# A change to a kernel

A Trainium2 kernel in raw Bass. Each change is traced through the code before it is run; then its result is given, and at the end why.

## The inputs

From the reference program:

~~~python
D_MODEL = 1024
BATCH = 1
SEQ = 512
DEPTH = 1
CHUNK = 128
RET_HEADS = 4
RET_DK = 128
RET_DV = 256
RET_QK_W = RET_HEADS * RET_DK
RET_V_W = RET_HEADS * RET_DV
SGU_GROUPS = 4
SGU_W = 1024
SGU_GW = SGU_W // SGU_GROUPS
D_FF = 2816
CONV_W = 3
ROPE_BASE = 10000.0
EPS = 1e-6
IN_SPLITS = (RET_QK_W, RET_QK_W, RET_V_W, RET_V_W, SGU_W, SGU_W, D_MODEL, D_MODEL)
IN_W = sum(IN_SPLITS)
HEAD_DIM = 64
A_HEADS = 8
A_KV_HEADS = 2
IDX_HEADS = 8
IDX_DIM = 64
TOPK_MAX = 256
B_HEADS = 8
B_KV_HEADS = 2
WINDOW = 128
Q_BLOCK = 128
D_FF_2 = 4 * D_MODEL
ROPE_THETA = 10000.0
RMS_EPS = 1e-6
LN_EPS = 1e-6
A_Q = A_HEADS * HEAD_DIM
A_KV = A_KV_HEADS * HEAD_DIM
IDX_Q = IDX_HEADS * IDX_DIM
B_Q = B_HEADS * HEAD_DIM
B_KV = B_KV_HEADS * HEAD_DIM
SPLIT_SIZES = (A_Q, A_KV, A_KV, IDX_Q, IDX_DIM, IDX_HEADS, B_Q, B_KV, B_KV, D_MODEL, D_MODEL)
D_IN = sum(SPLIT_SIZES)
_drawn_inputs = setup_inputs
def setup_inputs(seed=0):
    out = dict(first_inputs(seed))
    for name, value in second_inputs(seed + 1).items():
        if name != "x":
            out[name + "_2"] = value
    return out
def setup_inputs(seed=0):
    import zlib
    import numpy as np
    out = dict(_drawn_inputs(seed))
    spreads = {}
    factors = {'sgu_ln_b': 3.733,
     'b_spatial': 4.121,
     'conv_b': 3.042,
     'attn_norm_w_2': 8.0,
     'idx_k_norm_w_2': 8.0,
     'idx_k_norm_b_2': 8.0,
     'sinks_2': 41.012,
     'mlp_norm_w_2': 4.093,
     'final_norm_w_2': 8.05}
    for name, (base, spread) in spreads.items():
        noise = np.random.default_rng([zlib.crc32(name.encode()), seed]).standard_normal(out[name].shape)
        drawn = base * np.exp(spread * noise) if base else spread * noise
        out[name] = __import__('jax').numpy.asarray(drawn.astype(out[name].dtype))
    for name, factor in factors.items():
        out[name] = (out[name] * factor).astype(out[name].dtype)
    return out
~~~

## The kernel

This version passes the check below. Parts that the changes do not touch are left out, as marked.

~~~python
import concourse.bass as bass
from concourse import mybir
from contextlib import ExitStack
P = 128
D = 1024
S = 512
NT = S // P
KT = D // P
RET_H, RET_DK, RET_DV = 4, 128, 256
SGU_G = 4
FF = 2816
FB = FF // P
FF2 = 4096
HD = 64
HEADS, KV_HEADS = 8, 2
TOPK = min(256, S // 4)
EPS = 1e-6
NEG = -1.0e30
LOWEST = -3.0e38
STRIP = (2 * NT - 1) * P
IN1_G = 2 * RET_H * RET_DK + RET_H * RET_DV
IN1_U = IN1_G + RET_H * RET_DV
IN1_SV = IN1_U + D
IN1_AR = IN1_SV + D
IN1_AS = IN1_AR + D
IN2_AK = 512
IN2_IQ2 = 1024
IN2_BQ = 1352
IN2_BK = 1864
IN2_GA = 2120
IN2_GB = 3144
IB_W = IN2_BQ - IN2_IQ2
PAIRS = 2 * NT * HEADS
TILE = [0, 1, 2, 3, 3, 2, 1, 0]
HEAD = [0, 4, 1, 5, 2, 6, 3, 7]
GA_IN = 6
GA_PARTS = 4 * (KT - GA_IN)
PARTS = [1 + 2 * n for n in range(GA_PARTS)] + [23 + n * 11 // 13 for n in range(13)] + [34, 34, 35]
A_T_AT = [2, 3, 4, 5, 6]
def part_of(n):
    if n < GA_PARTS:
        return 0, GA_IN + n // 4, n % 4, 4
    n -= GA_PARTS
    return 1, n // 2, n % 2, 2
def attention_steps():
    steps = []
    for p in range(PAIRS // 2 + 4):
        step = []
        for kind, back in (("logits", 0), ("probs_T", 2), ("values", 3)):
            if 0 <= p - back < PAIRS // 2:
                step += [(kind, 2 * (p - back)), (kind, 2 * (p - back) + 1)]
        if p > 4 and p % 4 == 3:
            step.append(("out_T", p // 4 - 1))
        step += [("a_T", n) for n, at in enumerate(A_T_AT) if at == p]
        step += [("part", n) for n, at in enumerate(PARTS) if at == p]
        steps.append(step)
    return steps
def in_order(rank):
    return [e for step in ATTENTION for e in sorted(step, key=rank)]
def has_ticket(kind, n):
    if kind == "part":
        return part_of(n)[2] == part_of(n)[3] - 1
    return kind != "values"
ATTENTION = attention_steps()
EVENTS = [e for step in ATTENTION for e in step]
ACT_EVENTS = in_order(lambda e: 0 if e[0] == "probs_T" else 1)
DVE_EVENTS = in_order(lambda e: {"logits": 2 * (e[1] % 2), "probs_T": 1}.get(e[0], 3))
TICKETED = [e for e in EVENTS if has_ticket(*e)]
RETENTION = [("scores", 0), ("scores", 1), ("values", 0), ("scores", 2), ("values", 1),
             ("scores", 3), ("values", 2), ("values", 3)]
TICKETS = [("h1", 8), ("conv_cols", 1), ("spatial_T", 1), ("qkvg", 24), ("qk_T", 8), ("ret", 24), ("sv", 8),
           ("u", 8), ("o_T", 8), ("mix", 8), ("a_ret", 8), ("y_ret", 8), ("a_sgu", 8), ("y_sgu", 8),
           ("out1", 8), ("h2", 8), ("up1", 2 * FB), ("down1", 8), ("h3", 8),
           ("kv_iq", 4), ("iq_ik", 4), ("b_q", 4), ("b_kv_0", 2), ("i_T", 5), ("b_kv_1", 2),
           ("index1", 8), ("g_b_0", 1), ("index2", 8), ("g_b_1", 1), ("index3", 8), ("g_b_2", 1), ("b_T", 5),
           ("g_b_3", 5), ("a_q", 4), ("g_a", GA_IN), ("attention", len(TICKETED)), ("y_a", 8),
           ("out2", 8), ("h4", 8),
           ("up2_0", 16), ("down2_0", 8), ("up2_1", 16), ("down2_1", 8)]
UNITS = [("qkvg", 12), ("sv", 4), ("u", 4), ("a_ret", 4), ("y_ret", 4), ("a_sgu", 4), ("y_sgu", 4),
         ("out1", 4), ("up1", FB), ("down1", FB // 2), ("kv_iq", 2), ("iq_ik", 2), ("b_q", 2),
         ("b_kv", 1), ("g_b", 4), ("a_q", 2), ("g_a", 4), ("y_b", 2), ("y_a", 2), ("out2", 4),
         ("up2_0", 8), ("down2_0", 8), ("up2_1", 8), ("down2_1", 8)]
def starts(parts):
    at, out = 0, {}
    for name, n in parts:
        out[name] = at
        at += n
    return out, at
T0, N_TICKETS = starts(TICKETS)
ROTATING, COLUMN_BANK, VALUES_BANK = 5, 5, 6
def banks():
    out, rotating = [], 0
    for t in range(N_TICKETS):
        n = t - T0["attention"]
        if not 0 <= n < len(TICKETED):
            out.append(t % 8)
        elif TICKETED[n][0] == "part":
            out.append(COLUMN_BANK)
        else:
            out.append(rotating % ROTATING)
            rotating += 1
    return out
BANK = banks()
TURN = [BANK[:t].count(BANK[t]) for t in range(N_TICKETS)]
U0, N_UNITS = starts(UNITS)
WARM = 12
UNIT = 2048
GIVEN = [0, *range(U0["out1"], N_UNITS)]
JOINT = {phase: U0[phase] + n - 2 for phase, n in (("out1", 4), ("down1", FB // 2), ("out2", 4), ("down2_1", 8))}
NEXT = {"out1": "up1", "down1": "kv_iq", "out2": "up2_0"}
def slot_tables():
    slot, free = {u: u % 2 for u in range(N_UNITS)}, {u: u for u in range(N_UNITS)}
    for phase, u in JOINT.items():
        slot[u], slot[u + 1] = (phase, 0), u % 2
        free[u], free[u + 1] = u - 1, u
        if phase in NEXT:
            slot[u + 2], slot[u + 3] = (u + 1) % 2, (phase, 1)
            free[u + 2], free[u + 3], free[u + 4] = u + 1, u + 1, u + 3
    return slot, free
SLOT, FREE = slot_tables()
def hi_count(u):
    return sum((v in GIVEN) == (u in GIVEN) for v in range(u + 1))
def event(kind, n):
    return T0["attention"] + TICKETED.index((kind, n))
def column_ticket(which, c):
    return event("part", next(n for n in range(len(PARTS)) if part_of(n)[:2] == (which, c) and has_ticket("part", n)))
B_KV = [T0["b_kv_0"], T0["b_kv_0"] + 1, T0["b_kv_1"], T0["b_kv_1"] + 1]
G_B = [T0["g_b_0"], T0["g_b_1"], T0["g_b_2"]] + [T0["g_b_3"] + n for n in range(5)]
G_A = [T0["g_a"] + c for c in range(GA_IN)] + [column_ticket(0, c) for c in range(GA_IN, KT)]
Y_B = [column_ticket(1, c) for c in range(KT)]
OTB_AT = 40
HI_AT = {1: U0["y_b"], GA_PARTS + 1: U0["y_b"] + 1, GA_PARTS + 9: U0["y_a"]}
def completion_order():
    order = list(range(N_TICKETS))
    for phase, h in (("out1", "h2"), ("down1", "h3"), ("out2", "h4")):
        o, h, k = T0[phase], T0[h], T0["kv_iq"]
        after = [o, o + 1, o + 2, o + 3, o + 4, h, h + 1, o + 5, o + 6, h + 2, h + 3, o + 7]
        if phase == "down1":
            after += [k, h + 4, h + 5, k + 1, h + 6, h + 7, k + 2, k + 3]
        for n, t in enumerate(after):
            order[t] = o + n
    return order
ORDER = completion_order()
class Count:
    def __init__(self, engine, sem):
        self.engine, self.sem, self.n = engine, sem, 0
    def up(self, instruction):
        instruction.then_inc(self.sem, 1)
        self.n += 1
    def wait(self):
        if self.n:
            self.engine.wait_ge(self.sem, self.n)
    def take(self, n=1):
        self.n += n
        self.engine.wait_ge(self.sem, self.n)
def two_blocks(nc: bass.Bass, a, out: bass.AP):
    f32 = mybir.dt.float32
    f32r = mybir.dt.float32r
    ALU = mybir.AluOpType
    ACT = mybir.ActivationFunctionType
    ctx = ExitStack()
    with ctx:
        BASE = (nc.sbuf_base + 31) // 32 * 32
        KB = 1024
        def at(name, shape, offset, dt=f32):
            return nc.alloc_sbuf_tensor_at(name, shape, dt, offset=int(BASE + offset))
        x = at("x", [P, NT, D], 0)
        hT_hi = at("hT_hi", [P, KT, S], 16 * KB, f32r)
        hT_lo = at("hT_lo", [P, KT, S], 32 * KB, f32r)
# ... lines 170 to 182 left out
        A = small0 + 3776 + 832
# ... lines 184 to 272 left out
        def slot_of(u):
            s = SLOT[u]
            return (w_hi[:, s, :], w_lo[:, s, :]) if s in (0, 1) else [tile[:, :] for tile in spare[s]]
        ps = ctx.enter_context(nc.psum_tensor("ps", [P, 8, S], f32))
        def sem(name):
            return ctx.enter_context(nc.semaphore(name))
# ... lines 279 to 286 left out
        unit_started = sem("unit_started")
        psum_ready = sem("psum_ready")
# ... lines 289 to 334 left out
        stored = sem("stored")
        def bank(t):
            return ps[:, BANK[t], :]
        def await_psum(engine, t, i=0):
            engine.wait_ge(psum_ready, i * 8 + (ORDER[t] + 1))
        def await_evacuated(engine, t, i=0):
            engine.wait_ge(evacuated[BANK[t]], i + (TURN[t] + 1))
        block = ctx.enter_context(nc.Block())
        @block.sync
        def _(sp):
            def load(u, src, k, i=0, per=0):
                if u >= 2 or per:
                    sp.wait_ge(unit_split, i * (2 * per) + 2 * (u - 1))
                if len(src.shape) == 4:
                    dst = raw[:, u % 2, :].rearrange("p (k h n) -> p k h n", k=k, h=2)
                    parts = [(dst[:, :, h, :], src[:, :, h, :]) for h in range(2)]
                else:
                    dst = raw[:, u % 2, 0:k * src.shape[2]].rearrange("p (k n) -> p k n", k=k)
                    parts = [(dst[:, h:h + k // 2, :], src[:, h:h + k // 2, :]) for h in (0, k // 2)]
                for part, of in parts:
                    sp.dma_start(part, of).then_inc(raw_loaded[u % 2], 16)
            def load_x(t):
                sp.dma_start(x[:, t, :], a["x"][0, t * P:(t + 1) * P, :]).then_inc(x_loaded[t], 16)
# ... lines 358 to 360 left out
            sp.dma_start(ident[:, :], a["ident"]).then_inc(ident_loaded, 16)
            def rows(name):
                return a[name].rearrange("(k p) n -> p k n", p=P)
            def wide(name, c, n=512):
                w = rows(name)
                return [w[:, h * 4:h * 4 + 4, c:c + n] for h in range(2)]
# ... lines 367 to 390 left out
            def narrow(phase, name, c, n=4):
                for j in range(n):
                    load(U0[phase] + j, rows(name)[:, :, c + j * 256:c + j * 256 + 256], KT)
# ... lines 394 to 398 left out
            def long(phase, name, n, row0=0):
                w = rows(name)
                with sp.Fori(0, n // 2) as i:
                    for j in range(2):
                        load(U0[phase] + j, w[:, bass.ds(i * 4 + (row0 + 2 * j), 2), :], 2, i, 2)
                if n % 2:
                    load(U0[phase] + n - 1, w[:, row0 + 2 * n - 2:row0 + 2 * n, :], 2)
# ... lines 406 to 412 left out
            def load_wide2(phase, c, n=512):
                for h, src in enumerate(wide("w_in2", c, n)):
                    load(U0[phase] + h, src, 4)
# ... lines 416 to 438 left out
        def _(pool):
            def split(u, i=0, first=False, n=UNIT):
                s = u % 2
                hi, lo = slot_of(u)
                given = u in GIVEN
                if not given:
                    pool.wait_ge(raw_loaded[s], i * 32 + 32 * (u // 2 + 1))
                    if u >= 2:
                        pool.wait_ge(unit_started, i * 2 + FREE[u])
                    nc.gpsimd.tensor_tensor(hi[:, 0:n], raw[:, s, 0:n], zero.broadcast_to([P, n]),
                                            ALU.add).then_inc(unit_hi, 1)
# ... lines 450 to 458 left out
            def split_all(u, end):
                if u % 2:
                    split(u)
                    u += 1
                with pool.Fori(0, (end - u) // 2) as i:
                    for s in range(2):
                        split(u + s, i)
                if (end - u) % 2:
                    split(end - 1)
# ... lines 468 to 484 left out
        def _(pe):
            h_in = Count(pe, h_made)
            def claim(t, i=0):
                if TURN[t]:
                    pe.wait_ge(evacuated[BANK[t]], i + TURN[t])
            def three(dst, a_hi, a_lo, b_hi, b_lo, start, stop):
                first = nc.tensor.matmul(dst, a_hi, b_hi, start=start, stop=False)
                nc.tensor.matmul(dst, a_hi, b_lo, start=False, stop=False)
                return first, nc.tensor.matmul(dst, a_lo, b_hi, start=False, stop=stop)
            def weights(u, k, n, i=0, per=0, wait=True):
                if wait:
                    pe.wait_ge(unit_split, i * (2 * per) + 2 * (u + 1))
                pair = slot_of(u + per)
                return [w[:, 0:k * n].rearrange("p (k n) -> p k n", k=k) for w in pair]
            def first_two_T(u, t, phase):
                for half in range(2):
                    for tt in (2 * half, 2 * half + 1):
                        await_h(phase, tt)
                    tok = slice(half * S // 2, (half + 1) * S // 2)
                    for c in range(4):
                        hi, lo = weights(u + c // 2, KT, 256, wait=half == 0 and c % 2 == 0)
                        if half == 0:
                            if c % 2:
                                h_transposes(phase, 2 + c // 2)
                            claim(t + c)
                        cc = slice(c % 2 * P, (c % 2 + 1) * P)
                        for kk in range(KT):
                            first, last = three(ps[:, BANK[t + c], tok], hi[:, kk, cc], lo[:, kk, cc],
                                                hT_hi[:, kk, tok], hT_lo[:, kk, tok], kk == 0, kk == KT - 1)
                            if half == 0 and c % 2 == 0 and kk == 0:
                                first.then_inc(unit_started, 1)
                        if half == 1:
                            last.then_inc(psum_ready, 1)
            def column(u, t, k, n, c, r_hi, r_lo, i=0, per=0, ready=None):
                hi, lo = weights(u, k, n, i, per, wait=c == 0)
                claim(t, i)
                for kk in range(k):
                    if ready:
                        ready(kk)
                    cc = slice(c * P, (c + 1) * P)
                    first, last = three(bank(t), hi[:, kk, cc], lo[:, kk, cc], r_hi[:, kk, :],
                                        r_lo[:, kk, :], kk == 0, kk == k - 1)
                    if c == 0 and kk == 0:
                        first.then_inc(unit_started, 1)
                last.then_inc(psum_ready, 1)
            def unit_T(u, t, k, n, r_hi, r_lo, i=0, per=0, ready=None):
                for c in range(n // P):
                    column(u, t + c, k, n, c, r_hi, r_lo, i, per, None if c else ready)
            def unit_N(u, t, k, n, k0, start, stop, i=0, per=0, after=None, tiles=range(NT)):
                for tt in tiles:
                    if after:
                        for next_ in ((0, 1), (2,), (3,), ())[tt]:
                            h_transposes(after, next_)
                            if after == "h1" and next_ == NT - 1:
                                table_transposes()
                            if next_ == (1 if after == "h1" else 0):
                                keep_warm(T0[after] + 2 * next_ + 2, WARM)
                        await_h(after, tt)
                    if tt == tiles[0]:
                        hi, lo = weights(u, k, n, i, per, wait=tt == 0)
                    if start:
                        claim(t + tt, i)
                    tok = slice(tt * P, (tt + 1) * P)
                    for kk in range(k):
                        first, last = three(ps[:, BANK[t + tt], 0:n], hT_hi[:, k0 + kk, tok],
                                            hT_lo[:, k0 + kk, tok], hi[:, kk, :], lo[:, kk, :],
                                            start and kk == 0, stop and kk == k - 1)
                        if tt == 0 and kk == 0:
                            first.then_inc(unit_started, 1)
                    if stop:
                        last.then_inc(psum_ready, 1)
            def unit_L(u, t, k0, l_hi, l_lo, start, stop, ready):
                hi, lo = weights(u, 2, D)
                for kk in range(2):
                    ready(k0 + kk)
                for tt in range(NT):
                    tok = slice(tt * P, (tt + 1) * P)
                    for half in range(2):
                        if start:
                            claim(t + 2 * tt + half)
                        for kk in range(2):
                            cc = slice(half * 512, half * 512 + 512)
                            first, last = three(bank(t + 2 * tt + half), l_hi[:, k0 + kk, tok],
                                                l_lo[:, k0 + kk, tok], hi[:, kk, cc], lo[:, kk, cc],
                                                start and kk == 0, stop and kk == 1)
                            if tt == 0 and half == 0 and kk == 0:
                                first.then_inc(unit_started, 1)
                        if stop:
                            last.then_inc(psum_ready, 1)
            def last_two_L(u, t, k0, l_hi, l_lo, ready, phase):
                both = [weights(u + j, 2, D, wait=j == 1) for j in range(2)]
                for kk in range(4):
                    ready(k0 + kk)
                for tt in range(NT):
                    tok = slice(tt * P, (tt + 1) * P)
                    for half in range(2):
                        cc = slice(half * 512, half * 512 + 512)
                        for kk in range(4):
                            hi, lo = both[kk // 2]
                            first, last = three(bank(t + 2 * tt + half), l_hi[:, k0 + kk, tok], l_lo[:, k0 + kk, tok],
                                                hi[:, kk % 2, cc], lo[:, kk % 2, cc], False, kk == 3)
                            if tt == 0 and half == 0 and kk % 2 == 0:
                                first.then_inc(unit_started, 1)
                        last.then_inc(psum_ready, 1)
                        if phase and half == 0 and tt >= 2:
                            h_transposes(phase, tt - 2)
            def long(phase, n, l_hi, l_lo, ready, after=None):
                for j in range(n - 2):
                    unit_L(U0[phase] + j, T0[phase], 2 * j, l_hi, l_lo, j == 0, False, ready)
                if phase in JOINT:
                    last_two_L(U0[phase] + n - 2, T0[phase], 2 * n - 4, l_hi, l_lo, ready, after)
                else:
                    for j in range(n - 2, n):
                        unit_L(U0[phase] + j, T0[phase], 2 * j, l_hi, l_lo, False, j == n - 1, ready)
            def transposes(t, blocks, width=P):
                claim(t)
                for n, src in enumerate(blocks):
                    k = src.shape[0]
                    last = nc.tensor.transpose(ps[:, BANK[t], n * width:n * width + width], src, ident[0:k, 0:k])
                last.then_inc(psum_ready, 1)
            def h_transposes(phase, tt):
                h_in.take()
                for half in range(2):
                    transposes(T0[phase] + 2 * tt + half,
                               [h_rows[:, 4 * half + n, tt * P:(tt + 1) * P] for n in range(4)])
            def keep_warm(t, n):
                claim(t)
                for _ in range(n):
                    nc.tensor.transpose(bank(t)[:, 0:P], ident[:, :], ident[:, :])
            def await_h(phase, tt):
                for half in range(2):
                    await_evacuated(pe, T0[phase] + 2 * tt + half)
            def narrow(phase, r_hi, r_lo, ready=None):
                for j in range(4):
                    unit_T(U0[phase] + j, T0[phase] + 2 * j, KT, 256, r_hi, r_lo, ready=ready if j == 0 else None)
            def wide(phase, n=512, after=None):
                for h in range(2):
                    unit_N(U0[phase] + h, T0[phase], 4, n, 4 * h, h == 0, h == 1, after=None if h else after)
            def table_transposes():
                pe.wait_ge(tables_loaded, 16 * 9)
                transposes(T0["conv_cols"], [conv_rows[:, n, :] for n in range(4)], 2 * FB)
                transposes(T0["spatial_T"], [spatial[:, g, :] for g in range(SGU_G)])
            pe.wait_ge(ident_loaded, 16)
            for b in range(2):
                for h in range(2):
                    unit_N(U0["qkvg"] + 2 * b + h, T0["qkvg"] + 4 * b, 4, 512, 4 * h, h == 0, h == 1,
                           after=None if b or h else "h1")
            with pe.Fori(1, 3) as i:
                for b in range(2):
                    for h in range(2):
                        unit_N(U0["qkvg"] + 2 * b + h, T0["qkvg"] + 4 * b, 4, 512, 4 * h, h == 0, h == 1, i, 4)
            for tt in range(NT):
                for w in range(2):
                    pe.wait_ge(qk_rotated, 4 * w + tt + 1)
                    transposes(T0["qk_T"] + 2 * tt + w, [qk[:, w, tt, h * P:(h + 1) * P] for h in range(RET_H)])
            for t in range(T0["qk_T"], T0["qk_T"] + 8):
# ... lines 641 to 643 left out
            for kind, h in RETENTION:
                if kind == "scores":
                    for mb in range(NT):
                        claim(t)
                        nc.tensor.matmul(bank(t), kT[:, h, mb * P:(mb + 1) * P], qT[:, h, :],
                                         start=True, stop=True).then_inc(psum_ready, 1)
                        held[h, mb] = t
                        t += 1
                else:
                    for mb in range(NT):
                        await_evacuated(pe, held[h, mb])
                    for pair in range(2):
                        claim(t)
                        for nn in range(2):
                            n0 = (2 * pair + nn) * P
                            for mb in range(NT):
                                last = nc.tensor.matmul(ps[:, BANK[t], nn * 256:nn * 256 + 256],
                                                        sT[:, h % 2, mb, n0:n0 + P],
                                                        v[:, mb, h * RET_DV:(h + 1) * RET_DV],
                                                        start=mb == 0, stop=mb == NT - 1)
                        last.then_inc(psum_ready, 1)
                        t += 1
            for b in range(2):
# ... lines 667 to 675 left out
            for c in range(KT):
                t = T0["mix"] + c
                claim(t)
                for n in range(NT):
                    last = nc.tensor.matmul(ps[:, BANK[t], n * P:(n + 1) * P], sv[:, n, c * P:(c + 1) * P],
                                            spatial_T[:, c // 2, :], start=True, stop=True)
                last.then_inc(psum_ready, 1)
            narrow("a_ret", hT_hi, hT_lo)
            for tt in range(NT):
                await_h("o_T", tt)
            narrow("y_ret", oT_hi, oT_lo)
            narrow("a_sgu", hT_hi, hT_lo)
            narrow("y_sgu", yT_hi, yT_lo, ready=lambda k: pe.wait_ge(lo_made, k + 1))
            long("out1", 4, mT_hi, mT_lo, ready=lambda k: pe.wait_ge(lo_made, KT + k + 1), after="h2")
            t, u = T0["up1"], U0["up1"]
            first_two_T(u, t, "h2")
            for j in range(2, 4):
                unit_T(u + j, t + 2 * j, KT, 256, hT_hi, hT_lo)
            with pe.Fori(1, FB // 4) as i:
                for j in range(4):
                    unit_T(u + j, t + 2 * j, KT, 256, hT_hi, hT_lo, i, 4)
            for j in range(FB // 4 * 4, FB):
                unit_T(u + j, t + 2 * j, KT, 256, hT_hi, hT_lo)
            long("down1", FB // 2, f_hi, f_lo, ready=lambda k: pe.wait_ge(f_made, k + 1),
                 after="h3")
            def head_pairs(src, tt, t):
                transposes(t, [src[:, tt, r * P:(r + 1) * P] for r in range(4)])
            def await_tickets(base, n):
                for t in range(base, base + n):
                    await_evacuated(pe, t)
            def index_scores(tt):
                n = (tt + 1) * P
                for h in range(HEADS):
                    t = T0[f"index{tt}"] + h
                    claim(t)
                    r = slice(HD * (h % 2), HD * (h % 2) + HD)
                    nc.tensor.matmul(ps[:, BANK[t], 0:n], qT_a[r, h // 2, tt * P:(tt + 1) * P], kT_a[r, 0:n],
                                     start=True, stop=True).then_inc(psum_ready, 1)
            def gb_column(c):
                column(U0["g_b"] + c // 2, G_B[c], KT, 256, c % 2, hT_hi, hT_lo)
            both = []
            for tt in range(NT):
                await_h("h3", tt)
                if tt == 0:
                    both = [weights(U0["kv_iq"] + h, 4, 512) for h in range(2)]
                t = T0["kv_iq"] + tt
                claim(t)
                tok = slice(tt * P, (tt + 1) * P)
                for kk in range(KT):
                    hi, lo = both[kk // 4]
                    first, last = three(bank(t), hT_hi[:, kk, tok], hT_lo[:, kk, tok], hi[:, kk % 4, :],
                                        lo[:, kk % 4, :], kk == 0, kk == KT - 1)
                    if tt == 0 and kk % 4 == 0:
                        first.then_inc(unit_started, 1)
                last.then_inc(psum_ready, 1)
                if tt < 2:
                    h_transposes("h3", tt + 2)
            wide("iq_ik", IB_W)
            wide("b_q")
            unit_N(U0["b_kv"], B_KV[0], KT, 256, 0, True, True, tiles=range(2))
            for tt in range(NT):
                pe.wait_ge(i_rotated, 3 * tt + 3)
                transposes(T0["i_T"] + tt, [kn[:, tt, 256:384], kn[:, tt, 384:512], ib[:, tt, 0:P], ib[:, tt, P:2 * P]])
            transposes(T0["i_T"] + 4, [ik2[:, tt, :, :].rearrange("p a d -> p (a d)") for tt in range(NT)])
            unit_N(U0["b_kv"], B_KV[2] - 2, KT, 256, 0, True, True, tiles=range(2, NT))
            await_tickets(T0["i_T"], 5)
            index_scores(1)
            gb_column(0)
            index_scores(2)
            gb_column(1)
            index_scores(3)
            gb_column(2)
            for tt in range(NT):
                pe.wait_ge(b_rotated, 2 * tt + 2)
                head_pairs(qn, tt, T0["b_T"] + tt)
            transposes(T0["b_T"] + 4, [bkv[:, tt, 0:P] for tt in range(NT)])
            for c in range(3, KT):
                gb_column(c)
            wide("a_q")
            for j in range(GA_IN // 2):
                unit_T(U0["g_a"] + j, T0["g_a"] + 2 * j, KT, 256, hT_hi, hT_lo)
            def column_part(n):
                which, c, part, parts = part_of(n)
                if which == 0:
                    u, t, k, width, cc, r_hi, r_lo = U0["g_a"] + c // 2, G_A[c], KT, 256, c % 2, hT_hi, hT_lo
                else:
                    u, t, k, width, cc, r_hi, r_lo = U0["y_b"] + c // 4, Y_B[c], 4, 512, c % 4, oTb_hi, oTb_lo
                if part == 0:
                    if which == 1 and c == 0:
                        pe.wait_ge(lo_made, 2 * KT + NT)
                    claim(t)
                hi, lo = weights(u, k, width, wait=part == 0 and cc == 0)
                col = slice(cc * P, (cc + 1) * P)
                for kk in range(k * part // parts, k * (part + 1) // parts):
                    first, last = three(bank(t), hi[:, kk, col], lo[:, kk, col], r_hi[:, kk, :], r_lo[:, kk, :],
                                        kk == 0, kk == k - 1)
                    if cc == 0 and kk == 0:
                        first.then_inc(unit_started, 1)
                if part == parts - 1:
                    last.then_inc(psum_ready, 1)
            def swa_value(kb, g):
                return bkv[:, kb, P + g * HD:P + (g + 1) * HD]
            def dsa_value(kb, g):
                return kn[:, kb, P + g * HD:P + (g + 1) * HD]
            await_tickets(T0["b_T"], 5)
            for kind, s in EVENTS:
                if kind == "part":
                    column_part(s)
                    continue
                if kind == "a_T":
                    t = event("a_T", s)
                    if s < NT:
                        pe.wait_ge(a_rotated, 2 * s + 2)
                        head_pairs(qn, s, t)
                    else:
                        transposes(t, [kn[:, tt, 0:P] for tt in range(NT)])
                    continue
                if kind == "out_T":
                    t = event("out_T", s)
                    pe.wait_ge(o2_made, s + 1)
                    transposes(t, [o2[:, s % 2, n * P:(n + 1) * P] for n in range(4)])
                    continue
                turn, h = s // HEADS, HEAD[s % HEADS]
                branch, tt = turn // NT, TILE[turn]
                k0 = 0 if branch else max(tt - 1, 0)
                nk = tt + 1 - k0
                if kind == "logits":
                    t = event("logits", s)
                    q, k = (qT_a, kT_a) if branch else (qT_b, kT_b)
                    if branch and s == NT * HEADS:
                        for n in range(5):
                            await_evacuated(pe, event("a_T", n))
                    claim(t)
                    r = slice(HD * (h // 4), HD * (h // 4) + HD)
                    nc.tensor.matmul(ps[:, BANK[t], 0:nk * P], q[r, h % 4, tt * P:(tt + 1) * P],
                                     k[r, k0 * P:(tt + 1) * P], start=True, stop=True).then_inc(psum_ready, 1)
                elif kind == "probs_T":
                    pe.wait_ge(probs_made, s + 1)
                    transposes(event("probs_T", s), [probs[:, s % 4, n * P:(n + 1) * P] for n in range(nk)])
                else:
                    value = dsa_value if branch else swa_value
                    b = VALUES_BANK + turn % 2
                    if s % HEADS == 0 and turn < 2:
                        await_evacuated(pe, max(t for t in range(T0["attention"]) if BANK[t] == b))
                    elif s % HEADS == 0:
                        pe.wait_ge(o2_made, turn - 1)
                    await_evacuated(pe, event("probs_T", s))
                    for n in range(nk):
                        last = nc.tensor.matmul(ps[:, b, h * HD:(h + 1) * HD], probs_T[:, s % 4, n * P:(n + 1) * P],
                                                value(k0 + n, h // 4), start=n == 0, stop=n == nk - 1)
                    last.then_inc(values_made, 1)
            for turn in range(NT, 2 * NT):
                await_evacuated(pe, event("out_T", turn))
            for j in range(2):
                unit_T(U0["y_a"] + j, T0["y_a"] + 4 * j, 4, 512, oTa_hi, oTa_lo)
            long("out2", 4, m2_hi, m2_lo, ready=lambda k: pe.wait_ge(lo_made, 2 * KT + NT + k + 1), after="h4")
            for half in range(2):
                t, u = T0[f"up2_{half}"], U0[f"up2_{half}"]
# ... lines 834 to 837 left out
                long(f"down2_{half}", 8, f2_hi, f2_lo,
                     ready=lambda k, half=half: pe.wait_ge(f2_made, 16 * half + k + 1))
        FIRST_STEPS = [("B", 0), ("B", 1), ("C", 0), ("C", 1), ("B", 2), ("B", 3), ("C", 2), ("C", 3)]
        STEPS = [("A", 0), ("B", 0), ("A", 1), ("C", 0), ("B", 1), ("A", 2), ("C", 1), ("B", 2),
                 ("A", 3), ("C", 2), ("B", 3), ("C", 3)]
        def steps(kind):
            return FIRST_STEPS if kind == "none" else STEPS
        @block.scalar
        def _(act):
# ... lines 847 to 851 left out
            def evacuate(t, dst, func, src=None):
                await_psum(act, t)
                nc.scalar.activation(dst, bank(t) if src is None else src, func).then_inc(evacuated[BANK[t]], 1)
            def give_hi(u, i=0, per=0, started=False, n=UNIT):
                s = u % 2
                act.wait_ge(raw_loaded[s], i * (16 * per) + 32 * (u // 2 + 1))
                if started:
                    act.wait_ge(unit_started, FREE[u])
                nc.scalar.activation(slot_of(u)[0][:, 0:n], raw[:, s, 0:n], ACT.Copy).then_inc(hi_given, 1)
            def load_gain(n, src):
                act.dma_start(gain[:, n, :], src.partition_broadcast(P)).then_inc(gains_loaded, 16)
# ... lines 863 to 907 left out
            def decay_exp(h):
                act.wait_ge(decay_arg, h + 1)
                nc.scalar.activation(decay[:, h % 2, :], decay[:, h % 2, :], ACT.Exp).then_inc(decay_made, 1)
# ... lines 911 to 1005 left out
            boundary("norm", T0["down1"], T0["h3"])
            for n, name in enumerate(("ik_norm_w", "ik_norm_b")):
                act.dma_start(ik_gain[:, n, :], a[name].partition_broadcast(P)).then_inc(ik_gain_loaded, 16)
            def evacuate_pairs(t, dst):
                evacuate(t, dst.rearrange("p (r g d) -> p g r d", r=4, g=2), ACT.Copy,
                         bank(t).rearrange("p (g r d) -> p g r d", g=2, r=4))
            def evacuate_T(base, dst):
                for tt in range(NT):
                    evacuate(base + tt, dst[:, :, tt * P:(tt + 1) * P], ACT.Copy,
                             bank(base + tt).rearrange("p (r n) -> p r n", r=4))
            def index_positive(tt):
                n = (tt + 1) * P
                for h in range(HEADS):
                    s = (tt - 1) * HEADS + h
                    t = T0[f"index{tt}"] + h
                    await_psum(act, t)
                    if s >= HEADS:
                        act.wait_ge(hot, 2 * KT + s - HEADS + 1)
                    nc.scalar.activation(relu[:, h, 0:n], ps[:, BANK[t], 0:n],
                                         ACT.Relu).then_inc(evacuated[BANK[t]], 1)
            def evacuate_bkv(tt):
                evacuate(B_KV[tt], bkv[:, tt, :], ACT.Copy, ps[:, BANK[B_KV[tt]], 0:2 * P])
            def gate_b(c):
                evacuate(G_B[c], sig_b[:, c, :], ACT.Sigmoid)
# ... lines 1030 to 1033 left out
            give_hi(U0["b_q"], started=True)
            for tt in range(NT):
                t = T0["iq_ik"] + tt
                evacuate(t, ib[:, tt, :], ACT.Copy, ps[:, BANK[t], 0:IB_W])
            give_hi(U0["b_q"] + 1, started=True)
            act.wait_ge(ik_stats, NT)
            nc.scalar.activation(ik_stat[:, 40:44], ik_stat[:, 25:33:2], ACT.Sqrt, bias=eps).then_inc(ik_rms, 1)
            give_hi(U0["b_kv"], started=True)
            for tt in range(NT):
                evacuate_pairs(T0["b_q"] + tt, qn[:, tt, :])
            give_hi(U0["g_b"], started=True)
            evacuate_bkv(0)
            evacuate_bkv(1)
            evacuate_T(T0["i_T"], qT_a)
            evacuate(T0["i_T"] + 4, kT_a[:, :], ACT.Copy)
            evacuate_bkv(2)
            evacuate_bkv(3)
            index_positive(1)
            give_hi(U0["g_b"] + 1, started=True)
            gate_b(0)
            index_positive(2)
            gate_b(1)
            index_positive(3)
            give_hi(U0["g_b"] + 2, started=True)
            gate_b(2)
            evacuate_T(T0["b_T"], qT_b)
            evacuate(T0["b_T"] + 4, kT_b[:, :], ACT.Copy)
            gate_b(3)
            give_hi(U0["g_b"] + 3, started=True)
            gate_b(4)
            gate_b(5)
            give_hi(U0["a_q"], started=True)
            gate_b(6)
            gate_b(7)
            give_hi(U0["a_q"] + 1, started=True)
            give_hi(U0["g_a"], started=True)
            for tt in range(NT):
                evacuate_pairs(T0["a_q"] + tt, qn[:, tt, :])
            give_hi(U0["g_a"] + 1, started=True)
            act.wait_ge(hot, 2 * KT + (NT - 1) * HEADS)
            for c in range(GA_IN):
                evacuate(G_A[c], sig_a[:, c, :], ACT.Sigmoid)
                if c % 2 and c < GA_IN - 1:
                    give_hi(U0["g_a"] + c // 2 + 2, started=True)
            for kind, s in ACT_EVENTS:
                if kind == "logits":
                    turn, h = s // HEADS, HEAD[s % HEADS]
                    nk = TILE[turn] + 1 if turn >= NT else min(TILE[turn] + 1, 2)
                    if s % HEADS == 0 and turn >= 2:
                        act.wait_ge(o2_made, turn - 1)
                    await_evacuated(act, event("logits", s))
                    nc.scalar.activation(probs[:, s % 4, 0:nk * P], probs[:, s % 4, 0:nk * P], ACT.Exp,
                                         bias=nm[:, turn % 2, h:h + 1], scale=-1.0,
                                         accum_out=rs[:, turn % 2, h:h + 1]).then_inc(probs_made, 1)
                    if s % HEADS == HEADS - 1 and turn < NT:
                        act.wait_ge(sinks_arg, turn + 1)
                        nc.scalar.activation(sink_e[:, turn % 2, :], sink_e[:, turn % 2, :],
                                             ACT.Exp).then_inc(sinks_exp, 1)
                    k = s - OTB_AT
                    if k == 0:
                        await_evacuated(act, event("out_T", NT - 1))
                    if 0 <= k < NT:
                        hi_out.up(nc.scalar.activation(oTb_hi[:, k, :], oTb[:, k, :], ACT.Copy))
                elif kind == "probs_T" and s % 2:
                    turn = s // HEADS
                    nk = TILE[turn] + 1 if turn >= NT else min(TILE[turn] + 1, 2)
                    t = event("probs_T", s)
                    if s >= 4:
                        act.wait_ge(values_made, s - 3)
                    evacuate(t, probs_T[:, s % 4, 0:nk * P], ACT.Copy, ps[:, BANK[t], 0:nk * P])
                elif kind == "out_T":
                    t = event("out_T", s)
                    view = bank(t).rearrange("p (k n) -> p k n", k=4)
                    tok = slice(TILE[s] * P, (TILE[s] + 1) * P)
                    if s < NT:
                        evacuate(t, oTb[:, :, tok], ACT.Copy, view)
                    else:
                        await_psum(act, t)
                        hi_out.up(nc.scalar.activation(oTa_hi[:, :, tok], view, ACT.Copy))
                elif kind == "a_T":
                    t = event("a_T", s)
                    if s < NT:
                        evacuate(t, qT_a[:, :, s * P:(s + 1) * P], ACT.Copy, bank(t).rearrange("p (r n) -> p r n", r=4))
                    else:
                        evacuate(t, kT_a[:, :], ACT.Copy)
                elif kind == "part":
                    which, c, part, parts = part_of(s)
                    if which == 0 and part == parts - 1:
                        evacuate(G_A[c], sig_a[:, c, :], ACT.Copy)
                    if s in HI_AT:
                        give_hi(HI_AT[s], started=True)
            nc.scalar.activation(sig_a[:, GA_IN:KT, :], sig_a[:, GA_IN:KT, :], ACT.Sigmoid).then_inc(sigmoids_made, 1)
            give_hi(U0["y_a"] + 1, started=True)
            await_evacuated(act, event("logits", PAIRS - 1))
# ... lines 1128 to 1130 left out
            for c in range(KT):
# ... lines 1132 to 1136 left out
                hi_out.up(nc.scalar.activation(m2_hi[:, c, :], sig_a[:, c, :], ACT.Copy))
            for u in range(JOINT["out2"], U0["up2_0"] + 2):
                give_hi(u, started=True)
            boundary("plain", T0["out2"], T0["h4"])
# ... lines 1141 to 1158 left out
        def _(dve):
# ... lines 1160 to 1165 left out
            V = nc.vector
            def boundary(kind, tin, tout, post, pre):
                for which, tt in steps(kind):
                    c = 2 * tt + (which == "B")
                    tok = slice(tt * P, (tt + 1) * P)
                    if which == "A" and kind == "norm":
# ... lines 1172 to 1183 left out
                        row = x[:, tt, :].rearrange("p (k n) -> p k n", k=KT)
                        V.tensor_tensor(row, row, h_added[:, :, tok], ALU.add).then_inc(x_added, 1)
                    elif which == "A" and kind == "plain":
                        for half in range(2):
                            t = tin + 2 * tt + half
                            cc = slice(half * 512, half * 512 + 512)
                            await_psum(dve, t)
                            V.tensor_tensor(x[:, tt, cc], bank(t), x[:, tt, cc], ALU.add).then_inc(evacuated[BANK[t]], 1)
                    elif which == "B":
                        rms_in.take()
# ... lines 1194 to 1211 left out
                    elif which == "C" and tout is not None:
                        for half in range(2):
# ... lines 1214 to 1216 left out
                            V.tensor_tensor(hT_lo[dst], bank(t).rearrange("p (k n) -> p k n", k=4),
                                            hT_hi[dst].bitcast(f32), ALU.subtract).then_inc(evacuated[BANK[t]], 1)
            def low(u, n=UNIT):
                hi, lo = slot_of(u)
                dve.wait_ge(hi_given, hi_count(u))
                for c in (slice(0, n // 2), slice(n // 2, n)):
                    V.tensor_tensor(lo[:, c], raw[:, u % 2, c], hi[:, c].bitcast(f32),
                                    ALU.subtract).then_inc(unit_split, 1)
# ... lines 1225 to 1255 left out
            def rope(src, dst, heads, half, table, tt, tmp, tile_of, count):
# ... lines 1257 to 1268 left out
                else:
                    last.then_inc(evacuated[BANK[tile_of]], 1)
                    await_evacuated(dve, tile_of)
                step.wait()
# ... lines 1273 to 1278 left out
            def decay_args(h):
                if h:
                    dve.wait_ge(decay_arg, h)
                step.up(V.tensor_scalar(decay[:, h % 2, :], distance[:, :], 0.0, lg[:, h:h + 1], ALU.max, ALU.mult))
                step.up(V.tensor_scalar(decay[:, 2, :], distance[:, :], 0.0, gm[0][:, 4 + h:5 + h], ALU.min, ALU.mult))
                step.wait()
                V.tensor_tensor(decay[:, h % 2, :], decay[:, h % 2, :], decay[:, 2, :], ALU.add).then_inc(decay_arg, 1)
# ... lines 1286 to 1354 left out
            def y_low(c):
                hi_in.take()
                lo_out.up(V.tensor_tensor(yT_lo[:, c, :], uT[:, c, :], yT_hi[:, c, :].bitcast(f32), ALU.subtract))
# ... lines 1358 to 1371 left out
            def gate(t, gates, g_ticket, c):
                await_psum(dve, t)
                await_evacuated(dve, g_ticket)
                V.tensor_tensor(gates[:, c, :], bank(t), gates[:, c, :], ALU.mult).then_inc(evacuated[BANK[t]], 1)
            def gate_and_merge(base, gates, other, merged, g_tickets, hi, lo, other_tickets, late=None):
                def low(c):
                    hi_in.take()
                    lo_out.up(V.tensor_tensor(lo[:, c, :], merged[:, c, :], hi[:, c, :].bitcast(f32), ALU.subtract))
# ... lines 1380 to 1389 left out
            def columns(phase):
                return [T0[phase] + c for c in range(KT)]
# ... lines 1392 to 1521 left out
            for kind, s in DVE_EVENTS:
                turn, h = s // HEADS, HEAD[s % HEADS]
                if kind == "logits":
# ... lines 1525 to 1534 left out
                    V.tensor_tensor_reduce(out=probs[:, s % 4, 0:nk * P], in0=ps[:, BANK[t], 0:nk * P], in1=added,
                                           scale=-(HD ** -0.5), scalar=least, op0=ALU.add, op1=ALU.min,
                                           accum_out=nm[:, turn % 2, h:h + 1]).then_inc(evacuated[BANK[t]], 1)
                    if s % HEADS == HEADS - 1 and not branch:
                        await_evacuated(dve, t)
                        V.tensor_tensor(sink_e[:, turn % 2, :], nm[:, turn % 2, :], sink, ALU.add).then_inc(sinks_arg, 1)
                    k = s - OTB_AT - 1
                    if 0 <= k < NT:
# ... lines 1543 to 1552 left out
                elif kind == "values" and s % HEADS == HEADS - 1:
                    b = turn % 2
                    if turn < NT:
                        dve.wait_ge(sinks_exp, turn + 1)
                        dve.wait_ge(probs_made, s + 1)
                        step.up(V.tensor_tensor(rs[:, b, :], rs[:, b, :], sink_e[:, b, :], ALU.add))
# ... lines 1559 to 1561 left out
                    if turn >= 2:
                        await_psum(dve, event("out_T", turn - 2))
                    dve.wait_ge(values_made, s + 1)
                    step.wait()
                    V.tensor_tensor(o2[:, b, :].rearrange("p (h d) -> p h d", h=HEADS),
                                    ps[:, VALUES_BANK + b, :].rearrange("p (h d) -> p h d", h=HEADS),
                                    ri[:, b, :, None].broadcast_to([P, HEADS, HD]), ALU.mult).then_inc(o2_made, 1)
                elif kind == "out_T" and s >= NT:
                    t = event("out_T", s)
# ... lines 1571 to 1582 left out
            for half in range(2):
                with dve.Fori(0, 2) as i:
                    for j in range(8):
                        t = T0[f"up2_{half}"] + j
                        await_psum(dve, t, i)
                        if j:
                            dve.wait_ge(f2_made, i * 8 + (16 * half + j))
                        V.tensor_scalar(f2_t[:, j % 4, :], bank(t), 0.0, None, ALU.max).then_inc(evacuated[BANK[t]], 1)
                        dve.wait_ge(f2_hi_made, i * 8 + (16 * half + j + 1))
                        at_ = bass.ds(i * 8 + j, 1)
# ... lines 1593 to 1602 left out
_INS = {"x": "x", "g_pre_mix": "g_pre_mix", "w_in": "w_in", "ret_decay_logit": "ret_decay_logit",
# ... lines 1604 to 1611 left out
_LAYERED = {"attn_norm", "w_in2", "ik_norm_w", "ik_norm_b", "w_branch_a", "w_branch_b", "w_out2",
            "mlp_norm", "w_up2", "w_down2"}
def _tables(np):
    def rope(half):
        inv = (1.0 / (10000.0 ** (np.arange(half, dtype=np.float64) / half))).astype(np.float32)
        ang = np.arange(S, dtype=np.float32)[:, None] * inv[None, :]
        c, s = np.cos(ang.astype(np.float64)), np.sin(ang.astype(np.float64))
        t = np.stack([c, -s, s], axis=1).astype(np.float32)
        return np.ascontiguousarray(t.reshape(NT, P, 3, half).transpose(1, 0, 2, 3))
    q, k = np.arange(P)[:, None], np.arange(P)[None, :]
    band = np.concatenate([np.where(k > q, 0.0, NEG), np.where(k <= q, 0.0, NEG)], axis=1)
    distance = np.arange(STRIP)[None, :] - (NT - 1) * P - np.arange(P)[:, None]
    return {"rope1": rope(RET_DK // 2), "rope2": rope(HD // 2), "band": band.astype(np.float32),
            "distance": distance.astype(np.float32), "ident": np.eye(P, dtype=np.float32)}
def kernel(**inputs):
# ... lines 1627 to 1632 left out
    def declare(name, array):
        arrays[f"in_{name}"] = array
        a[name] = nc.dram_tensor(f"in_{name}", array.shape, _mybir.dt.from_np(array.dtype),
                                 kind="ExternalInput").ap()
# ... lines 1637 to 1642 left out
    out = nc.dram_tensor("out", (1, S, D), _mybir.dt.float32, kind="ExternalOutput").ap()
# ... lines 1644 to 1647 left out
~~~

## The check

Each version is built for the chip and then run in the instruction-level simulator with its race detector on. The run must end, and the outputs must be finite and agree with the reference within bounds. A version can fail by a data race, a semaphore race, a deadlock, NaN or inf, wrong values, a read of memory that it has not written, or a refusal by the build. The simulator fills memory that was never written with NaN and refuses most reads of bytes that still belong to an earlier tile. The race detector takes semaphore waits and drains, with what follows from them, as order. Queue order serves between TensorE's matmuls and transposes, except in the row-tile case below; on another engine it does not order a compute instruction's write after an earlier compute instruction's read, whatever the distance. It also counts as data races, when nothing orders them, two engines on one PSUM bank and 32-partition quadrant, reads included; two matmuls from different row tiles of one tiling mode into one bank and quadrant; and two Pool instructions in which different Q7 cores both read or both write the same 16 partitions, the cores being counted from each operand's start partition. A wait on an engine's compute instruction covers its earlier compute instructions. Most reads of SBUF or PSUM bytes last written under another tensor's name are refused, padding included.

## Change 1, to the kernel above

~~~diff
--- before.py
+++ after.py
@@ -571,6 +571,30 @@
                                 first.then_inc(unit_started, 1)
                         if stop:
                             last.then_inc(psum_ready, 1)
+            def unit_rows(u, t, k0, l_hi, l_lo, start, stop, ready):
+                hi, lo = weights(u, 2, D)
+                for kk in range(2):
+                    ready(k0 + kk)
+                for tt in range(NT):
+                    tok = slice(tt * P, (tt + 1) * P)
+                    if start:
+                        claim(t + 2 * tt)
+                        claim(t + 2 * tt + 1)
+                    for kk in range(2):
+                        for n, (left_, right) in enumerate(((l_hi, hi), (l_hi, lo), (l_lo, hi))):
+                            for turn in range(2):
+                                for rows in range(2):
+                                    half = (rows + turn) % 2
+                                    r = slice(rows * HD, (rows + 1) * HD)
+                                    last = nc.tensor.matmul(
+                                        bank(t + 2 * tt + half), left_[r, k0 + kk, tok],
+                                        right[r, kk, half * 512:half * 512 + 512],
+                                        start=start and kk == 0 and n == 0 and turn == 0,
+                                        stop=stop and kk == 1 and n == 2 and turn == 1)
+                                    if tt == 0 and kk == 0 and n == 0 and turn == 0 and rows == 0:
+                                        last.then_inc(unit_started, 1)
+                                    if stop and kk == 1 and n == 2 and turn == 1:
+                                        last.then_inc(psum_ready, 1)
             def last_two_L(u, t, k0, l_hi, l_lo, ready, phase):
                 both = [weights(u + j, 2, D, wait=j == 1) for j in range(2)]
                 for kk in range(4):
@@ -590,12 +614,13 @@
                             h_transposes(phase, tt - 2)
             def long(phase, n, l_hi, l_lo, ready, after=None):
                 for j in range(n - 2):
-                    unit_L(U0[phase] + j, T0[phase], 2 * j, l_hi, l_lo, j == 0, False, ready)
+                    unit = unit_L if phase in JOINT else unit_rows
+                    unit(U0[phase] + j, T0[phase], 2 * j, l_hi, l_lo, j == 0, False, ready)
                 if phase in JOINT:
                     last_two_L(U0[phase] + n - 2, T0[phase], 2 * n - 4, l_hi, l_lo, ready, after)
                 else:
                     for j in range(n - 2, n):
-                        unit_L(U0[phase] + j, T0[phase], 2 * j, l_hi, l_lo, False, j == n - 1, ready)
+                        unit_rows(U0[phase] + j, T0[phase], 2 * j, l_hi, l_lo, False, j == n - 1, ready)
             def transposes(t, blocks, width=P):
                 claim(t)
                 for n, src in enumerate(blocks):
~~~

### Trace

1. The diff, hunk by hunk. Hunk 1 adds `unit_rows`, which uses banks `t + 2*tt` and `t + 2*tt + 1`, semaphores `unit_started` and `psum_ready`, the slots given by `weights(u, 2, D)`, and operand slices of 64 partitions (`HD = 64`). Hunk 2 makes `long` choose `unit_L` for a phase in `JOINT` and `unit_rows` otherwise, for units 0 to n-3. Hunk 3 replaces `unit_L` by `unit_rows` for the last two units of a phase not in `JOINT`.

2. Which phases reach the new code? `JOINT` holds `out1`, `down1`, `out2` and `down2_1`. The calls of `long` on the PE are those four and `down2_0`. Only `down2_0` therefore takes `unit_rows`, with n = 8: six units from the first loop (j = 0 to 5), and j = 6, 7 from the second. `start` is true for j = 0 and `stop` for j = 7, as before.

3. Operands. `left_[r, k0 + kk, tok]` is 64 partitions by 128 columns, from partition 0 or 64. `right[r, kk, half*512:half*512+512]` is 64 partitions by 512 columns from the same start. `weights(u, 2, D)` views 2 x 1024 = 2048 elements, so `half` = 1 ends at 1024. The output is 128 partitions by 512 fp32, one bank of 2 KiB. Both operands start at the same partition, so the row tile is 0 or 64 consistently. The bytes are those `unit_L` read, under the same names. Nothing is unwritten or out of bounds.

4. Arithmetic coverage. Per `kk` and `n`, the order is: turn 0, rows 0, half 0; turn 0, rows 1, half 1; turn 1, rows 0, half 1; turn 1, rows 1, half 0. Each half gets both row groups, so the 128-row contraction is complete. The three products hi·hi, hi·lo, lo·hi are the ones in `three`.

5. Do the start flags clear something wrongly? With j = 0, `kk` = 0, `n` = 0, turn 0, the matmul of rows 0 starts half 0 and that of rows 1 starts half 1. The turn 1 matmuls carry `start=False` and add. Each bank is begun once, and the two banks differ, so no flag clears the other group's bits. The logic of accumulation holds if the issue order is the execution order in each bank.

6. Counts. `unit_started` rises at `tt == 0 and kk == 0 and n == 0 and turn == 0 and rows == 0`, one time per unit, like `unit_L`. `psum_ready` rises at `stop and kk == 1 and n == 2 and turn == 1`, for rows 0 and rows 1: 2 per `tt`, 8 in the phase, matching `("down2_0", 8)`. `claim` is done twice per `tt` before the writes, with the same thresholds. No total moves, so there is no sign of a deadlock.

7. Is the order between row tiles in one bank supplied by anything? Take `tt` = 0 of the first unit, T = `T0["down2_0"]`. Matmul 2 is rows 64-127 into `bank(T + 1)`. Matmul 3 is rows 0-63 into `bank(T + 1)`. They touch the same bank and all four quadrants, from row tiles 64 and 0 of one tiling mode. Between them stands no `wait_ge` and no drain: the only PE waits in the loop body are the two `claim` calls, before `kk`. The Trainium skill's PSUM page says that different row tiles cannot access one bank at the same time and that software must synchronise them; it reports error 1004, or silently wrong sums at small widths, for two such writes. The check takes queue order between TensorE instructions except across row tiles of one tiling mode that write one bank and quadrant. This pair is therefore unordered.

8. Does the pairing also occur elsewhere? Matmul 1 (rows 0, `bank(T)`) and matmul 4 (rows 1, `bank(T)`) are the second pair, with two matmuls between. In the next `n`, matmul 5 (rows 0, `bank(T)`) follows matmul 4 (rows 1, `bank(T)`) directly. A middle trip, j = 4, `tt` = 2, gives banks of T + 4 and T + 5 with the same four-step pattern. The last, j = 7, `tt` = 3, `kk` = 1, `n` = 2, does it again. Swapping halves with `(rows + turn) % 2` keeps only the matmuls within one `turn` apart; it does not separate one turn from the next.

9. Could pc-order completion close it? The TensorE page of the Trainium skill says matmuls start and end in program order, but packed row tiles start about 4 ns apart while each lasts hundreds of ns, so matmuls 2 and 3 can overlap in one bank. Monotone completion does not keep them apart. The question stays open against the kernel.

10. Which bank does each `psum_ready` increment stand for? In the stop unit at turn 1, rows 0 gives half 1 and increments first; rows 1 gives half 0 and increments second. `await_psum` for ticket T + 2*tt waits for `ORDER + 1`, and `ORDER` is the identity for `down2_0`, since `completion_order` moves no ticket of that phase. So the wait for half 0 is met when the half 1 matmul has finished, and the last matmul into the half 0 bank is still later in the queue. A reader of half 0 such as the printed plain boundary line `V.tensor_tensor(x[:, tt, cc], bank(t), x[:, tt, cc], ALU.add)` would read a bank that TensorE is still writing. The reader of `down2_0` is left out, so its kind is not certain, but any reader going through `await_psum` on that ticket meets it. In `unit_L` half 0 finished before half 1 began, so this inversion is new.

11. Phases before `down2_0`. `out1`, `down1` and `out2` keep `unit_L` and `last_two_L` unchanged, since each is in `JOINT`. The earlier 64-row matmuls, `index_scores` and the logits, write a separate ticket bank each. Nothing new precedes `down2_0`.

12. Weighing. The first fault in issue order is matmul 2 against matmul 3 of the first `down2_0` unit, certain on every schedule because no wait exists between them. The inverted `psum_ready` order is a second race, later and of the same class. Sums would probably be right in value if executed in order, and counts balance, so neither wrong values nor a hang is expected ahead of it. The forecast is a data race on a PSUM bank between row tiles.

Verdict before the run: it fails with a data race (chance of passing: 3 in 100).

### Result

The version failed with a data race.

~~~text
PsumBankConflict: PSUM bank conflict (core 0): PE WRITE(ps) and the earlier PE WRITE(ps) both use PSUM bank 2, partitions 0-31, and nothing orders them: the earlier instruction is PE instruction #6106 and engine PE is only synchronized with PE instructions through #6056. PSUM collision: two Tensor Engine matmuls from different row tiles (stationary operands at SBUF partitions 64 and 0, tiling mode 64x128) write the same PSUM bank quadrant (partitions 0-127 and 0-127) without ordering. The PE array runs different row tiles of one tiling mode concurrently; on trn2 this is NRT error 1004 (PSUM_COLLISION) at 4 or more fp32 columns per matmul and silently wrong sums at 1-2 columns.
Prior Instruction I-7031 :  PE Matmult out=[dt.float32@ps_set+1024:[[4096, 128], [1, 512]]] in=[dt.float32r@w_hi_55_set+262656:[[4096, 64], [1, 512]], dt.float32r@f2_hi_128_set+524288:[[8192, 64], [1, 128]]] start_tensor_calc=True stop_tensor_calc=False tile_size=(64, 128) tile_position=(64, 0) 
Current Instruction I-7032 :  PE Matmult out=[dt.float32@ps_set+1024:[[4096, 128], [1, 512]]] in=[dt.float32r@w_hi_55_set+512:[[4096, 64], [1, 512]], dt.float32r@f2_hi_128_set:[[8192, 64], [1, 128]]] start_tensor_calc=False stop_tensor_calc=False tile_size=(64, 128) tile_position=(0, 0) 
~~~

## Trying a fix

Step 7 found this pair: I-7031 is matmul 2 (partition 64, `start=True`) and I-7032 is matmul 3 (partition 0), both in bank 2, with PE synchronized only through #6056, before #6106. Step 10's reversed `psum_ready` order is mended in the same lines.

~~~diff
--- before.py
+++ after.py
@@ -287,4 +287,5 @@
         unit_started = sem("unit_started")
         psum_ready = sem("psum_ready")
+        row_turn = sem("row_turn")
         evacuated = [sem(f"evacuated{b}") for b in range(8)]
         dve_step = sem("dve_step")
@@ -485,4 +486,5 @@
         def _(pe):
             h_in = Count(pe, h_made)
+            row_turns = Count(pe, row_turn)
             def claim(t, i=0):
                 if TURN[t]:
@@ -581,9 +583,11 @@
                         claim(t + 2 * tt)
                         claim(t + 2 * tt + 1)
-                    for kk in range(2):
-                        for n, (left_, right) in enumerate(((l_hi, hi), (l_hi, lo), (l_lo, hi))):
-                            for turn in range(2):
-                                for rows in range(2):
-                                    half = (rows + turn) % 2
+                    for turn in range(2):
+                        if turn:
+                            row_turns.wait()
+                        for kk in range(2):
+                            for n, (left_, right) in enumerate(((l_hi, hi), (l_hi, lo), (l_lo, hi))):
+                                for half in range(2):
+                                    rows = (half + turn) % 2
                                     r = slice(rows * HD, (rows + 1) * HD)
                                     last = nc.tensor.matmul(
@@ -596,4 +600,6 @@
                                     if stop and kk == 1 and n == 2 and turn == 1:
                                         last.then_inc(psum_ready, 1)
+                        if not turn:
+                            row_turns.up(last)
             def last_two_L(u, t, k0, l_hi, l_lo, ready, phase):
                 both = [weights(u + j, 2, D, wait=j == 1) for j in range(2)]
~~~

Each turn keeps one row tile per bank, and the wait separates the turns. A bank's next unit also follows a wait: the next `tt`'s, or for `tt` = 3 the next unit's first. Half 0 now finishes first, matching its `psum_ready` ticket. All old counts stay; `row_turn` adds 32 increments and needs one more semaphore. The left-out readers and the changed sum order are small risks. Chance of passing: 90 in 100.

The patched version passed the check.

The run confirms that one `row_turns.wait()` per `tt` orders every swap of row tiles in a bank for the checker; the patched version was not run on a chip. It cures the fault and keeps the 64-row matmuls. It gives up alternation at every product: the tiles swap banks once per `tt`, with no overlap across that swap. Finishing half 0 first, the mend for step 10, was not tested alone.

## Why change 1 failed

The rule is that queue order serves between TensorE instructions except across row tiles, so two matmuls from different row tiles of one tiling mode that write one bank and quadrant need a semaphore wait or a drain to order them. The check states it, and the Trainium skill's PSUM page leaves that synchronisation to software. Before the change `unit_L` protected these lines: each matmul contracts 128 partitions, so no bank was written from two row tiles. A chip would be affected too: the PSUM page reports error 1004 at 4 or more fp32 columns, and these matmuls have 512.

The trace in hindsight. Step 7 decided it, naming the very pair of the message. Three side remarks are false. Step 1 describes three hunks; the diff has two, and the second holds both edits to `long`. Step 6 says "`claim` is done twice per `tt`"; the calls stand under `if start`, so only j = 0 makes them, 8 in all. Step 11 says the older 64-row matmuls "write a separate ticket bank each"; `index_scores` issues 24 of them over 8 banks, so banks recur, and `claim`'s wait on `evacuated` orders each reuse. The result settles step 9's doubt for the checker. Step 10's inverted `psum_ready` order follows from `(rows + turn) % 2`, but no run showed it as a fault; its reader rests partly on left-out lines. The patched version lacks it, since the inner loop now runs over `half` and issues half 0 first.

To carry over. When a TensorE contraction is split into row tiles, list the output bank and quadrants of each consecutive matmul and check that no bank and quadrant is written from a second row tile without a semaphore wait or a drain that orders the two writes; alternating two banks without such an order fails at the turn where the tiles swap.
